# A change to a kernel

A Trainium2 kernel in raw Bass. Each change is traced through the code before it is run; then its result is given, and at the end why.

## The inputs

From the reference program:

~~~python
D_MODEL = 2048
BATCH = 1
SEQ = 256
DEPTH = 2
PLE_DIM = 256
D_FF = 4 * D_MODEL
NORM_EPS = 1e-6
ROPE_THETA = 500000.0
ROPE_FRACTION = 4
QBLK = 128
A_WIDTH = D_MODEL // 2
A_DV = 128
A_HEADS = A_WIDTH // A_DV
A_DC = A_DV // 2
A_IN = 3 * A_WIDTH
DIFF_SUBLN_EPS = 1e-5
B_WIDTH = D_MODEL // 2
B_HEAD = 64
B_HEADS = B_WIDTH // B_HEAD
DECAY_LORA = max(32, int(round(1.8 * D_MODEL ** 0.5 / 32)) * 32)
AAA_LORA = max(32, int(round(1.8 * D_MODEL ** 0.5 / 32)) * 32)
GATE_LORA = max(32, int(round(0.6 * D_MODEL ** 0.8 / 32)) * 32)
B_IN = 3 * B_WIDTH + DECAY_LORA + AAA_LORA + GATE_LORA
LNX_EPS = 64e-5
AB_IN = A_IN + B_IN
C_HEADS = 16
C_HEAD_DIM = D_MODEL // C_HEADS
C_KV_HEADS = 4
C_REP = C_HEADS // C_KV_HEADS
C_WIDTH = C_HEADS * C_HEAD_DIM
IDX_HEADS = 16
IDX_DIM = 64
TOPK_MAX = 256
LN_EPS = 1e-6
C_IN = C_WIDTH + 2 * C_KV_HEADS * C_HEAD_DIM + IDX_HEADS * IDX_DIM + IDX_DIM + IDX_HEADS
kernel_name = 'hybrid_diffattn_rwkv7_dsa_block'
~~~

The reference program's inputs, by name, type and shape:

~~~text
x: float32 [1, 256, 2048]
p: float32 [2, 1, 256, 256]
positions: int32 [1, 256]
mix_pre_g: float32 [2, 2048]
mix_post_g: float32 [2, 2048]
mlp_pre_g: float32 [2, 2048]
mlp_post_g: float32 [2, 2048]
w_mlp_up: float32 [2, 2048, 8192]
w_mlp_down: float32 [2, 8192, 2048]
w_ple_proj: float32 [2, 256, 2048]
w_ple_gate: float32 [2, 2048, 2048]
ple_post_g: float32 [2, 2048]
ab_w_in: float32 [1, 2048, 6592]
ab_w_out: float32 [1, 2048, 2048]
diff_lq1: float32 [1, 64]
diff_lk1: float32 [1, 64]
diff_lq2: float32 [1, 64]
diff_lk2: float32 [1, 64]
diff_subln_g: float32 [1, 128]
rwkv_mu: float32 [1, 3520]
rwkv_w0: float32 [1, 1024]
rwkv_w2: float32 [1, 96, 1024]
rwkv_a0: float32 [1, 1024]
rwkv_a2: float32 [1, 96, 1024]
rwkv_g2: float32 [1, 256, 1024]
rwkv_k_k: float32 [1, 1024]
rwkv_k_a: float32 [1, 1024]
rwkv_r_k: float32 [1, 16, 64]
rwkv_lnx_g: float32 [1, 1024]
rwkv_lnx_b: float32 [1, 1024]
c_w_in: float32 [1, 2048, 4176]
c_w_out: float32 [1, 2048, 2048]
idx_k_g: float32 [1, 64]
idx_k_b: float32 [1, 64]
~~~

## The kernel

This version passes the check below. Parts that the changes do not touch are left out, as marked.

~~~python
from contextlib import ExitStack, contextmanager
import math
import numpy as np
import concourse.bass as bass
from concourse import mybir
F32 = mybir.dt.float32
F32R = mybir.dt.float32r
BF16 = mybir.dt.bfloat16
I32 = mybir.dt.int32
ALU = mybir.AluOpType
ACT = mybir.ActivationFunctionType
AX = mybir.AxisListType
P = 128
T = 256
TT = T // P
D = 2048
KT = D // P
# ... lines 18 to 40 left out
def plan_slabs(plan):
    base, s = {}, 0
    for st in plan:
        parts = {"ab": (("ab_in", 13), ("ab_out", 4)), "c": (("c_in", 9), ("c_out", 4))}.get(
            st, ((st, 32),) if st.startswith("mlp") else ((st, 4),))
        for name, n in parts:
# ... lines 47 to 51 left out
        self.eng, self.sem, self.n, self.extra = eng, sem, 0, 0
# ... lines 53 to 63 left out
def build(nc, A, plan=FULL):
# ... lines 65 to 67 left out
    def sem(name):
        if name not in sems:
            sems[name] = ctx.enter_context(nc.semaphore(name))
        return sems[name]
# ... lines 72 to 78 left out
    psum = ctx.enter_context(nc.psum_tensor("psum", [P, 8 * 512], F32))
    bank = [psum[:, i * 512:(i + 1) * 512] for i in range(8)]
    h = at("h", [P, TT, D], F32, 0)
    uTh = at("uTh", [P, KT, T], F32R, 16)
    uTl = at("uTl", [P, KT, T], F32R, 32)
# ... lines 84 to 100 left out
    gpre = at("gpre", [P, 4, KT], F32, 119.375)
# ... lines 102 to 142 left out
    av = at("av", [P, TT, BW], F32, 191.5)
    gv = [at(f"gv{tt}", [P, BW], F32, (179.5, 199.5)[tt]) for tt in range(TT)]
    kkv = at("kkv", [P, TT, BW], F32, 16)
    zprev_v = at("zprev_v", [P, TT, W], F32, 24)
    mu_v = at("mu_v", [P, W], F32, 28)
    kk0 = za[:, :, AW:3 * AW].rearrange("p t (f c) -> p t f c", f=2)[:, :, :, 0:W]
    p_kk = at("p_kk", [P, BW], F32, 199.5)
    kk_sq = at("kk_sq", [P, BW], F32, 199.5)
    w2 = at("w2", [P, BW], F32, 0)
    a2 = at("a2", [P, BW], F32, 4)
    g2 = at("g2", [P, 2, BW], F32, 8)
    p_ka = at("p_ka", [P, BW], F32, 48)
    p_rk = at("p_rk", [P, BW], F32, 52)
    lnx_g = at("lnx_g", [P, BW], F32, 72)
    lnx_b = at("lnx_b", [P, BW], F32, 76)
    rkr = at("rkr", [P, TT, BW], F32, 56)
    loraT = at("loraT", [P, 4, T], F32, 203.5)
    ex1 = [at(f"ex1{tt}", [P, BW], F32, (92, 100)[tt]) for tt in range(TT)]
    ex2 = [at(f"ex2{tt}", [P, BW], F32, (84, 104)[tt]) for tt in range(TT)]
    ex3 = [at(f"ex3{tt}", [P, BW], F32, (80, 108)[tt]) for tt in range(TT)]
    bon = at("bon", [P, TT, B_HEADS], F32, 118)
    nrm = at("nrm", [P, TT, B_HEADS], F32, 118.125)
    WL = at("WL", [P, 8, 4], F32, 118.25)
    XA = [at("XA0", [P, 4, 8, P], F32, 80), at("XA1", [P, 5, 8, P], F32, 124)]
    AR = (slice(0, 4, 3), slice(0, 5, 4))
    XT = [[XA[tt][:, (i, (0, 1, 3, 4)[i])[tt]] for i in range(4)] for tt in range(TT)]
    MT = [at(f"MT{tt}", [P, 16, CH], F32, (96, 108)[tt]) for tt in range(TT)]
    Ti = [at(f"Ti{tt}", [P, 16, CH], F32, (100, 0)[tt]) for tt in range(TT)]
    Y1 = [at(f"Y1{tt}", [P, 16, CH], F32, (104, 4)[tt]) for tt in range(TT)]
    NT = at("NT", [P, TT, 16, CH], F32, 16)
    PT = at("PT", [P, TT, 16, CH], F32, 24)
    QT = at("QT", [P, TT, 16, CH], F32, 32)
    TTi = at("TTi", [P, TT, 16, CH], F32, 40)
    Xs = at("Xs", [P, BW], F32, 183.5)
    Us = at("Us", [P, BW], F32, 187.5)
    ST = at("ST", [P, 2, 8, CH], F32, 203.5)
    sq0 = at("sq0", [P, BW], F32, 40)
    GAIN = {"ab_in": 0, "c_in": 1, "mlp0": 2, "mlp1": 3}
    def w_chunks(w, Q):
        v = w.rearrange("(Q q k p) n -> Q q p k n", q=4, k=4, p=P)
        return [v[Q, q] for q in range(4)]
    order = []
    for st_ in plan:
        order += {"ab": ["ab_in", "ab_out"], "c": ["c_in", "c_out"]}.get(st_, [st_])
    width = lambda st: C_W if st == "c_in" else W
    nxt = {a: (order[i + 1] if i + 1 < len(order) else None) for i, a in enumerate(order)}
    prv = {a: (order[i - 1] if i else None) for i, a in enumerate(order)}
    read_out = {"ab_in": ("ev_ab_in", 1, 12), "ab_out": ("m_out", 1, 3), "c_in": ("ev_c_in", 1, 8),
                "c_out": ("m_out", 1, 3), "mlp0": ("ev_dn", 1, 15), "mlp1": ("ev_dn", 1, 15),
                "ple0": ("ev_ple", 1, 3), "ple1": ("ev_ple", 1, 3)}
    updates = lambda st: st != order[0] and not st.endswith("_out")
    counts = {"m_sq": lambda st: 0 if st.endswith("_in") else 8,
              "m_out": lambda st: 4 if st.endswith("_out") else 0,
              "h_ready": lambda st: 8 if updates(st) else 0, "m_last": lambda st: 2 if updates(st) else 0,
              "m_gained": lambda st: 6 if updates(st) else 0, "rstd_m": lambda st: 2 if updates(st) else 0,
              "gpost": lambda st: 0 if st.endswith("_in") else 16,
              "tile_mm": lambda st: 0 if st.endswith("_in") else 1,
              "tile_out": lambda st: 0 if st.endswith("_in") else 1,
              "tile_ev": lambda st: 1 if st.startswith("ple") else 0,
              "ev_ab_in": lambda st: 0, "ev_c_in": lambda st: 0,
# ... lines 203 to 211 stand in the diff
        counts[kind] = lambda st, n_=n_: n_ if st.startswith("ple") else 0
    def mark(kind, st, v):
        before = order[:order.index(st)] if st in order else order
        return sem(kind), sum(counts[kind](a) for a in before) + v
    landed = [sem(f"landed{q}") for q in range(4)]
    hi_ready, lo_ready = sem("hi_ready"), sem("lo_ready")
    mm_used = sem("mm_used")
    def load_slab(sp, s, w, col, n, first=False):
        for q in range(4):
            if not first:
                sp.wait_ge(mm_used, 4 * s - 3 + q)
            sp.dma_start(raw[:, q, :, 0:n], w[q][:, :, bass.ds(col, n)]).then_inc(landed[q], 16)
    def split_hi(act, s, q, n=W):
        act.wait_ge(landed[q], 16 * (s + 1))
        act.activation(whi[:, q, :, 0:n], raw[:, q, :, 0:n], ACT.Copy).then_inc(hi_ready, 1)
    def split_lo(dve, s, q, n=W):
        dve.wait_ge(hi_ready, 4 * s + q + 1)
        dve.tensor_tensor(wlo[:, q, :, 0:n], raw[:, q, :, 0:n], whi[:, q, :, 0:n].bitcast(F32),
                          ALU.subtract).then_inc(lo_ready, 1)
    def mm_chunk(pe, q, par_, n, tiles, lhs):
        for k in range(4):
            for tt in tiles:
                o = bank[2 * par_ + tt][:, 0:n]
                xh = lhs[0][:, 4 * q + k, tt * P:(tt + 1) * P]
                xl = lhs[1][:, 4 * q + k, tt * P:(tt + 1) * P]
                hi, lo = whi[:, q, k, 0:n], wlo[:, q, k, 0:n]
                pe.matmul(o, xh, hi, start=(q == 0 and k == 0), stop=False)
                pe.matmul(o, xh, lo, start=False, stop=False)
                last = pe.matmul(o, xl, hi, start=False, stop=(q == 3 and k == 3))
        return last
    def mm_slab(pe, s, par_, n=W, free=None, before=None, lhs=(uTh, uTl)):
        if free:
            pe.wait_ge(*free)
        for q in range(4):
            if before:
                before(q)
            pe.wait_ge(lo_ready, 4 * s + q + 1)
            mm_chunk(pe, q, par_, n, range(TT), lhs).then_inc(mm_used, 1)
    def mm_last_slab(pe, s, par_, free, before=None, lhs=(uTh, uTl)):
        pe.wait_ge(*free)
        for q in range(2):
            pe.wait_ge(lo_ready, 4 * s + q + 1)
            mm_chunk(pe, q, par_, W, range(TT), lhs).then_inc(mm_used, 1)
        if before:
            before()
        pe.wait_ge(lo_ready, 4 * s + 4)
        mm_chunk(pe, 2, par_, W, (0,), lhs)
        mm_chunk(pe, 3, par_, W, (0,), lhs).then_inc(sem("tile_mm"), 1)
        for q in (2, 3):
            mm_chunk(pe, q, par_, W, (1,), lhs).then_inc(mm_used, 1)
    def T_pe(pe, st, src, ready, b):
        for pr in range(2):
            g = 2 * b + pr
            if g >= 4:
                pe.wait_ge(*mark("xT_lo", st, g - 3))
            if g == 3 and st == order[0]:
                pe.wait_ge(sem("gpre_ready"), 1)
            if g == 3 and st.startswith("ple"):
                pe.wait_ge(*mark("pT", st, 1))
            for kk in range(2):
                for tt in range(TT):
                    if pr == 0 and kk == 0:
                        pe.wait_ge(*ready(tt, b))
                    c = (2 * pr + kk) * P
                    last = pe.transpose(bank[4 + g % 4][:, (2 * kk + tt) * P:(2 * kk + tt + 1) * P],
                                        src(tt, b)[:, c:c + P], ident[:])
            last.then_inc(sem("xT"), 1)
    def T_act(act, st, b, gain=None):
        for pr in range(2):
            g = 2 * b + pr
            act.wait_ge(*mark("xT", st, g + 1))
            for kk in range(2):
                k = 2 * g + kk
                sc = 1.0 if gain is None else gpre[:, gain, k:k + 1]
                last = act.activation(uTh[:, k, :], bank[4 + g % 4][:, kk * T:(kk + 1) * T], ACT.Copy, scale=sc)
            last.then_inc(sem("xT_hi"), 1)
    def T_dve(dve, st, b, gain=None):
        for pr in range(2):
            g = 2 * b + pr
            dve.wait_ge(*mark("xT_hi", st, g + 1))
            for kk in range(2):
                k = 2 * g + kk
                x = bank[4 + g % 4][:, kk * T:(kk + 1) * T]
                if gain is None:
                    last = dve.tensor_tensor(uTl[:, k, :], x, uTh[:, k, :].bitcast(F32), ALU.subtract)
                else:
                    last = dve.scalar_tensor_tensor(out=uTl[:, k, :], in0=x, scalar=gpre[:, gain, k:k + 1],
                                                    in1=uTh[:, k, :].bitcast(F32), op0=ALU.mult,
                                                    op1=ALU.subtract)
            last.then_inc(sem("xT_lo"), 1)
    def pe_first(pe, st, s, par_, src, ready, n=W, free=None):
        T_pe(pe, st, src, ready, 0)
        def before(q):
            for b in (q + 1,) if q < 3 else ():
                T_pe(pe, st, src, ready, b)
            pe.wait_ge(*mark("xT_lo", st, 2 * q + 2))
        mm_slab(pe, s, par_, n, free, before)
    def act_first(act, st, s, n, gain, squares=None):
        first = st == order[0]
        for b in range(4):
            if not first and b == 0:
                split_hi(act, s, 2, n)
            T_act(act, st, b, gain)
            if first:
                split_hi(act, s, b, n)
            if squares and b:
                squares(b - 1)
            if not first and b == 1:
                split_hi(act, s, 3, n)
        if squares:
            squares(3)
# ... lines 323 to 329 stand in the diff
        return bank[pair + j][:, 0:2 * P].rearrange("p (i c) -> p i c", c=P), slice(4 * b + 2 * j, 4 * b + 2 * j + 2), t
# ... lines 331 to 365 stand in the diff
        def run(q, tt, ks):
# ... lines 367 to 374 stand in the diff
                pe.matmul(o, xh, hi, start=(q == 0 and k == 0), stop=False)
                pe.matmul(o, xh, lo, start=False, stop=False)
# ... lines 377 to 425 stand in the diff
        tail_dve(dve, prev, 0)
        m_last(dve, prev, 0)
# ... lines 428 to 451 stand in the diff
            dve.wait_ge(*mark("h_sq", st, 8))
            rstd_from(dve, link, hss[:], rstd_h[:], D, NORM_EPS).then_inc(sem("rstd"), 1)
    def tail_act(act, st, tt, early=True):
        s = base[st] + {"mlp": 31, "ple": 3}.get(st[:3], 3)
        x, mb = bank[2 * (s % 2) + tt][:], m[:, tt, 3 * W:4 * W]
        done = (mm_used, 4 * s + 4) if tt else mark("tile_mm", st, 1)
        kept = st.endswith("_out")
        def squared(src):
            square(act, src, ssq[:, tt, 3:4], *mark("m_sq", st, 7 + tt))
        if early:
            if kept:
                act.wait_ge(*done)
                squared(x)
            elif st.startswith("ple"):
                act.wait_ge(*done)
                act.activation(gate[:, tt, :], x, ACT.Sigmoid).then_inc(sem("ev_ple" if tt else "tile_ev"), 1)
        if not early or tt == 0:
            if kept:
                act.activation(mb, x, ACT.Copy).then_inc(sem("m_out" if tt else "tile_out"), 1)
            else:
                act.wait_ge(*tile_final(st, tt))
                squared(mb)
    def tile_final(st, tt):
        if tt == 0:
            return mark("tile_out", st, 1)
        name, v = {"mlp": ("ev_dn", 16), "ple": ("gated", 4)}.get(st[:3], ("m_out", 4))
        return mark(name, st, v)
    def tail_dve(dve, st, tt):
        if st.endswith("_out"):
            return
        y = m[:, tt, 3 * W:4 * W]
        if st.startswith("mlp"):
            s = base[st] + 31
            dve.wait_ge(*((mm_used, 4 * s + 4) if tt else mark("tile_mm", st, 1)))
            last = dve.tensor_tensor(y, y, bank[2 * (s % 2) + tt][:], ALU.add)
        else:
            dve.wait_ge(*(mark("ev_ple", st, 4) if tt else mark("tile_ev", st, 1)))
            dve.wait_ge(*mark("emb", st, 4))
            last = dve.tensor_tensor(y, gate[:, tt, :], bank[6 + tt][:], ALU.mult)
        last.then_inc(sem(("ev_dn" if st.startswith("mlp") else "gated") if tt else "tile_out"), 1)
    def m_last(dve, st, tt):
        dve.wait_ge(*mark("gpost", st, 16))
        dve.wait_ge(*tile_final(st, tt))
        dve.tensor_tensor(mg[:, tt, :], m[:, tt, 3 * W:4 * W], gpost[:, 3 * W:4 * W],
                          ALU.mult).then_inc(sem("m_last"), 1)
    def tail_base_dve(dve, link, st):
        dve.wait_ge(*mark("m_sq", st, 6))
        link(dve.tensor_reduce(ssb[:], ssq[:, :, 0:3], AX.X, ALU.add))
        link(dve.tensor_scalar(ssb[:], ssb[:], -1.0 / D, -NORM_EPS, ALU.mult, ALU.add))
    RSQRT_MAGIC = 2667178300.0
    RSQRT_STEPS = tuple(3.0 * 2.0 ** e for e in (-26 / 27, -8 / 9, -2 / 3))
    def rstd_tile(dve, link, st, prev, tt):
        x, y, t = rstd_m[:, tt:tt + 1], nwt[:, 0, 0:1], nwt[:, 1, 0:1]
        dve.wait_ge(*mark("m_sq", prev, 7 + tt))
        link(dve.tensor_scalar(x, ssq[:, tt, 3:4], -1.0 / D, ssb[:, tt:tt + 1], ALU.mult, ALU.add))
        link(dve.tensor_scalar(y.bitcast(I32), x.bitcast(I32), 1, None, ALU.logical_shift_right))
        link(dve.tensor_scalar(y.bitcast(I32), y.bitcast(I32), -1.0, RSQRT_MAGIC, ALU.mult, ALU.add))
        for i, c in enumerate(RSQRT_STEPS):
            link(dve.scalar_tensor_tensor(out=t, in0=y, scalar=x, in1=y, op0=ALU.mult, op1=ALU.mult))
            last = dve.scalar_tensor_tensor(out=y if i < 2 else x, in0=t, scalar=c, in1=y, op0=ALU.add, op1=ALU.mult)
# ... lines 512 to 517 left out
    def h_update(dve, st, tt, b):
        dve.wait_ge(*(mark("m_gained", st, 2 * b + tt + 1) if b < 3 else mark("m_last", st, tt + 1)))
        x = m[:, tt, b * W:(b + 1) * W] if b < 3 else mg[:, tt, :]
        dve.scalar_tensor_tensor(out=h_src(tt, b), in0=x, scalar=rstd_m[:, tt:tt + 1], in1=h_src(tt, b),
                                 op0=ALU.mult, op1=ALU.add).then_inc(sem("h_ready"), 1)
# ... lines 523 to 565 left out
    def x_first(dve, link, st, s, n, gain):
        for b in range(4):
            T_dve(dve, st, b, gain)
# ... lines 569 to 574 left out
    def free_of(st, i):
        if i >= 2:
            return mark(read_out[st][0], st, read_out[st][1] * (i - 1))
        if prv[st] is None:
            return None
        name, by, v = read_out[prv[st]]
        return mark(name, prv[st], by * (v + i))
# ... lines 582 to 604 left out
        both = lambda x: (x[..., 0:CH], x[..., CH:P])
# ... lines 606 to 629 left out
    def act_setup(act):
        act.wait_ge(sem("gpre_T"), 1)
        act.activation(gpre[:], bank[7][:, 0:4 * KT], ACT.Copy).then_inc(sem("gpre_ready"), 1)
# ... lines 633 to 635 left out
    def step(fn, eng, s, st, nn, done, n=None, mid=None, skip=False, tail=False):
# ... lines 637 to 660 left out
    def T_mlp_split(eng, l, Q, j, high):
        eng.wait_ge(*mark("hT" if high else "hT_hi", f"mlp{l}", 4 * Q + j + 1))
        for pr in range(2):
            k = 4 * j + 2 * pr
            x = bank[4 + 2 * (j % 2) + pr][:]
            if high:
                last = eng.activation(hTh[:, k:k + 2, :], x, ACT.Copy)
            else:
                last = eng.tensor_tensor(hTl[:, k:k + 2, :], x, hTh[:, k:k + 2, :].bitcast(F32), ALU.subtract)
        last.then_inc(sem("hT_hi" if high else "hT_lo"), 1)
    def mlp_pe(pe, l, Q):
        st = f"mlp{l}"
# ... lines 673 to 698 left out
    def mlp_act(act, l, Q):
        st = f"mlp{l}"
        first = isinstance(Q, int) and Q == 0
        final = isinstance(Q, int) and Q == 3
        for r in range(8):
            s, j, par_ = base[st] + 8 * Q + r, r % 4, (base[st] + r) % 2
            def relu():
                act.wait_ge(mm_used, 4 * s + 4)
                if first and r == 0:
                    act.wait_ge(*mark("rstd", st, 1))
                for tt in range(TT):
                    last = act.activation(hid[:, j % 2, tt, :], bank[2 * par_ + tt][:], ACT.Relu,
                                          scale=rstd_h[:, tt:tt + 1])
# ... lines 712 to 718 left out
            step(split_hi, act, s, st, W,
                 relu if r < 4 else squares if final else None, skip=first and r == 0, tail=final and r == 7,
                 mid=(lambda: T_mlp_split(act, l, Q, 3, True)) if r == 4 else None)
    def mlp_dve(dve, l, Q):
        st = f"mlp{l}"
        first = isinstance(Q, int) and Q == 0
        final = isinstance(Q, int) and Q == 3
        for r in range(8):
# ... lines 727 to 733 left out
            def add():
                dve.wait_ge(mm_used, 4 * s + 4)
# ... lines 736 to 748 left out
    def ple_pe(pe, l):
        st = f"ple{l}"
        def emb(j):
            if j:
                pe.wait_ge(*mark("gated", f"ple{l}", j))
# ... lines 754 to 757 left out
            last.then_inc(sem("emb"), 1)
# ... lines 759 to 767 left out
    def ple_act(act, l):
        st = f"ple{l}"
        act.wait_ge(*mark("pT_mm", st, 1))
        act.activation(pT[:], bank[7][:], ACT.Copy).then_inc(sem("pT"), 1)
        act_tiled_first(act, st, base[st], W, None)
        for j in range(4):
            s = base[st] + j
            def sigmoid():
                act.wait_ge(mm_used, 4 * s + 4)
# ... lines 777 to 779 left out
                act.wait_ge(*mark("gated", f"ple{l}", j + 1))
                for tt in range(TT):
                    square(act, m[:, tt, j * W:(j + 1) * W], ssq[:, tt, j:j + 1], *mark("m_sq", st, 2 * j + tt + 1))
            step(split_hi, act, s, st, W if j < 3 else next_width(st), sigmoid, skip=(j == 0), tail=(j == 3))
    def ple_dve(dve, link, l):
        st = f"ple{l}"
        dve_tiled_first(dve, link, st, base[st], W, None)
        for j in range(4):
            s = base[st] + j
            def gated():
                dve.wait_ge(*mark("ev_ple", f"ple{l}", j + 1))
                dve.wait_ge(*mark("emb", f"ple{l}", j + 1))
# ... lines 792 to 794 left out
                last.then_inc(sem("gated"), 1)
            step(split_lo, dve, s, st, W if j < 3 else next_width(st), gated, skip=(j == 0), tail=(j == 3))
    OUT_CHUNKS = (((0, 0), (0, 1), (1, 0), (1, 1)), ((0, 2), (0, 3), (1, 2), (1, 3)))
    def out_keep_act(act, st, j, done):
        s = base[st] + j
        act.wait_ge(mm_used, done)
        if j == 0:
            act.wait_ge(*mark("xT", st, 8))
        for tt in range(TT):
            square(act, bank[2 * (s % 2) + tt][:], ssq[:, tt, j:j + 1], *mark("m_sq", st, 2 * j + tt + 1))
        for tt in range(TT):
            last = act.activation(m[:, tt, j * W:(j + 1) * W], bank[2 * (s % 2) + tt][:], ACT.Copy)
        last.then_inc(sem("m_out"), 1)
    def out_act(act, st):
        s = base[st]
        if st == "ab_out":
# ... lines 811 to 814 left out
            split_hi(act, s, 2)
            split_hi(act, s, 3)
            T_act(act, st, 2)
            T_act(act, st, 3)
            split_hi(act, s + 1, 0)
            split_hi(act, s + 1, 1)
            split_hi(act, s + 1, 2)
            split_hi(act, s + 1, 3)
            out_keep_act(act, st, 0, 4 * s + 6)
            split_hi(act, s + 2, 0)
            split_hi(act, s + 2, 1)
# ... lines 826 to 828 left out
        for j in range(2 if st == "ab_out" else 0, 4):
            step(split_hi, act, s + j, st, W if j < 3 else next_width(st),
# ... lines 831 to 859 left out
    def out_pair_pe(pe, st, src, ready):
        T_pe(pe, st, src, ready, 0)
        for v in range(2):
            for q in range(4):
# ... lines 864 to 872 left out
                pe.wait_ge(*mark("xT_lo", st, 2 * kc + 2))
                pe.wait_ge(lo_ready, 4 * (base[st] + v) + q + 1)
                for k in range(4):
                    for tt in range(TT):
                        o = bank[2 * (s % 2) + tt][:]
                        xh = uTh[:, 4 * kc + k, tt * P:(tt + 1) * P]
                        xl = uTl[:, 4 * kc + k, tt * P:(tt + 1) * P]
# ... lines 880 to 883 left out
                last.then_inc(mm_used, 1)
# ... lines 885 to 907 left out
    def tr_out(eng, name, outs, banks, me):
        for g, (o, rows, c0, c1) in enumerate(outs):
            if g % 2 == me:
                eng.wait_ge(sem(f"{name}_tr"), g + 1)
                x = bank[banks[g % len(banks)]][0:rows, c0:c1]
                ins = eng.activation(o, x, ACT.Copy) if me == 0 else eng.tensor_copy(o, x)
# ... lines 914 to 927 left out
        for tt in range(TT):
# ... lines 929 to 942 left out
    def rope(dve, link, x, tt, f0, half, tmp):
# ... lines 944 to 952 left out
        link(dve.tensor_tensor(x1, t[0], t[1], ALU.subtract))
# ... lines 954 to 957 left out
    ab_cols = [c if dst is za else A_IN + c for dst, c, _ in ab_slabs]
# ... lines 959 to 961 left out
    def ab_in_pe(pe):
        st, b = "ab_in", base["ab_in"]
        ev = sem("ev_ab_in")
        for i, (_, _, n) in enumerate(ab_slabs):
# ... lines 966 to 983 left out
    def ab_in_act(act):
        st, b = "ab_in", base["ab_in"]
        act_first(act, st, b, W, GAIN[st], x_squares(act, st))
        for i, (dst, col, n) in enumerate(ab_slabs):
            s, hd = b + i, i - H0
            if i:
                split_hi(act, s, 2, n)
                if 1 <= hd <= A_HEADS:
                    head_out_act(act, hd - 1)
                split_hi(act, s, 3, n)
# ... lines 994 to 998 left out
            if i + 1 < N_AB:
                nn = ab_slabs[i + 1][2]
                split_hi(act, s + 1, 0, nn)
                if i - 10 in range(TT):
                    lora_out_act(act, i - 10)
                split_hi(act, s + 1, 1, nn)
            if i == 0:
                act.wait_ge(*mark("rstd", st, 1))
            act.wait_ge(mm_used, 4 * s + 4)
            for tt in range(TT):
                last = act.activation(dst[:, tt, col:col + n], bank[2 * (s % 2) + tt][:, 0:n], ACT.Copy,
                                      scale=rstd_h[:, tt:tt + 1])
# ... lines 1011 to 1031 left out
    def ab_in_pool(pool):
# ... lines 1033 to 1041 left out
        for i, (_, col, n) in enumerate(ab_slabs[R0:]):
# ... lines 1043 to 1049 left out
            slot, c = i % 2, slice(col, col + n)
            before, mu_ = shift_at(i)
            if i == LAST:
                pool.wait_ge(mm_used, 4 * (base["ab_in"] + N_AB))
# ... lines 1054 to 1056 left out
    def shift_rows(eng, i):
        _, col, n = ab_slabs[R0 + i]
        slot, c = i % 2, slice(col, col + n)
        done, before = sem(f"shifted{slot}"), shift_at(i)[0]
# ... lines 1061 to 1077 left out
        for tt in range(TT):
# ... lines 1079 to 1093 left out
        for tt in range(TT):
# ... lines 1095 to 1103 left out
    def lora_params_pool(pool):
        pool.wait_ge(mm_used, 4 * (base["ab_in"] + N_AB) - 3)
# ... lines 1106 to 1108 left out
    def mix_dve(dve, link, i):
        _, col, n = ab_slabs[R0 + i]
# ... lines 1111 to 1114 left out
        before, mu_ = shift_at(i)
        z, d = zb[:, :, col:col + n], before[:, :, 0:n]
        link(dve.tensor_tensor(d, d, z, ALU.subtract))
# ... lines 1118 to 1124 left out
        last = rope(dve, link, x, tt, 0, HALF_A, rt)
# ... lines 1126 to 1129 left out
    def ab_in_dve(dve, link):
        st, b = "ab_in", base["ab_in"]
        x_first(dve, link, st, b, W, GAIN[st])
        for i, (_, _, n) in enumerate(ab_slabs):
# ... lines 1134 to 1168 left out
            if i == 2:
                dve.wait_ge(sem("lam_exp"), 1)
                link(dve.tensor_tensor(lam[:, 2:3], lam[:, 1:2], lam[:, 0:1], ALU.subtract))
# ... lines 1172 to 1178 left out
    PARTS3 = ((0, slice(0, P), 1), (1, slice(P, 3 * P), 2))
# ... lines 1180 to 1188 left out
    def head_transposes_act(act, hd):
        act.wait_ge(sem("qk_tr"), hd + 1)
        act.activation(qkT[:], bank[4], ACT.Copy).then_inc(sem("qkT"), 1)
    def head_scores_pe(pe, hd):
# ... lines 1193 to 1196 left out
        for tt, cols, _ in PARTS3:
            for c in range(2):
                r = slice(c * A_DC, (c + 1) * A_DC)
# ... lines 1200 to 1202 left out
    def head_mask_dve(dve, link, hd):
# ... lines 1204 to 1211 left out
        for tt, cols, _ in PARTS3:
# ... lines 1213 to 1215 left out
    def head_exp_act(act, hd):
# ... lines 1217 to 1219 left out
        for tt, cols, _ in PARTS3:
# ... lines 1221 to 1224 left out
    def head_weights_dve(dve, link, hd):
# ... lines 1226 to 1231 left out
        for tt, cols, _ in PARTS3:
# ... lines 1233 to 1248 left out
    def head_weights_act(act, hd):
        act.wait_ge(sem("a_wT_tr"), hd + 1)
        act.activation(atT[:], bank[7][:, 0:3 * P], ACT.Copy).then_inc(sem("a_wT"), 1)
    def head_values_pe(pe, hd):
        pe.wait_ge(sem("a_wT"), hd + 1)
        for tt, _, n in PARTS3:
# ... lines 1255 to 1258 left out
    def head_out_act(act, hd):
        act.wait_ge(sem("a_pv"), hd + 1)
        act.activation(za[:, :, hd * P:(hd + 1) * P], bank[5][:, 0:T], ACT.Copy).then_inc(sem("a_y"), 1)
# ... lines 1262 to 1273 left out
        for tt in range(TT):
# ... lines 1275 to 1288 left out
    def lora_out_act(act, tt):
        act.wait_ge(sem("lora_tr"), tt + 1)
        t = slice(tt * P, (tt + 1) * P)
        b2 = bank[7].rearrange("p (j t) -> p j t", j=4)
        act.activation(loraT[0:LW, 0:2, t], b2[0:LW, 0:2, :], ACT.Copy)
        act.activation(loraT[:, 2:4, t], b2[:, 2:4, :], ACT.Copy).then_inc(sem("lora_T"), 1)
# ... lines 1295 to 1303 left out
        for tt in range(TT):
# ... lines 1305 to 1309 left out
        for tt in range(TT):
# ... lines 1311 to 1329 left out
    half = lambda i: slice(CH * i, CH * i + CH)
    head = lambda p_, s_: slice(P * p_ + CH * s_, P * p_ + CH * s_ + CH)
# ... lines 1332 to 1345 left out
    def rwkv_pool(pool):
        pool.wait_ge(mm_used, 4 * (base["ab_in"] + N_AB))
        pool.dma_start(lnx_g[:], A["rwkv_lnx_g"][0].partition_broadcast(P)).then_inc(sem("lnx_in"), 16)
        pool.dma_start(lnx_b[:], A["rwkv_lnx_b"][0].partition_broadcast(P)).then_inc(sem("lnx_in"), 16)
        for tt in range(TT):
# ... lines 1351 to 1393 left out
    def gate_pe(pe, tt, hf, b):
        if tt + hf == 0:
            pe.wait_ge(sem("g2_in"), 16)
        o, c, t = bank[b], slice(hf * 512, hf * 512 + 512), slice(tt * P, (tt + 1) * P)
# ... lines 1398 to 1447 left out
        tt, h_ = c // 2, c % 2
# ... lines 1449 to 1458 left out
        tt, h_ = c // 2, c % 2
# ... lines 1460 to 1467 left out
        tt, h_ = c // 2, c % 2
# ... lines 1469 to 1486 left out
        tt, h_ = c // 2, c % 2
# ... lines 1488 to 1578 left out
    def rwkv_act(act):
# ... lines 1580 to 1582 left out
        act.activation(ex1[0][:], sums(4), ACT.Exp, scale=dec).then_inc(sem("ex"), 1)
        act.activation(ex2[0][:], sums(4), ACT.Exp, scale=-dec).then_inc(sem("ex"), 1)
        act.wait_ge(sem("cum"), 2)
        act.activation(ex1[1][:], sums(6), ACT.Exp, scale=dec).then_inc(sem("ex"), 1)
        act.wait_ge(sem("cum"), 3)
        act.activation(ex3[0][:], sums(0), ACT.Exp, scale=dec).then_inc(sem("ex"), 1)
        act.activation(ex2[1][:], sums(6), ACT.Exp, scale=-dec).then_inc(sem("ex"), 1)
        act.wait_ge(sem("cum"), 4)
        act.activation(ex3[1][:], sums(2), ACT.Exp, scale=dec).then_inc(sem("ex"), 1)
# ... lines 1592 to 1608 left out
        prologue(split_hi, act, "ab_out")
# ... lines 1610 to 1613 left out
    def x_out_of(act, tt):
        for g in range(8):
            act.wait_ge(sem("x_tr"), 8 * tt + g + 1)
            act.activation(x_outs[tt][g].rearrange("p k t -> p (k t)"), bank[XB[tt][g % len(XB[tt])]],
                           ACT.Copy).then_inc(sem("x_out"), 1)
    def gate_out(act, tt, hf, b):
        act.wait_ge(sem("rw_gm"), 2 * tt + hf + 1)
        act.activation(gv[tt][:, hf * 512:hf * 512 + 512], bank[b], ACT.Copy).then_inc(sem("rw_g"), 1)
    def decay_out(act, tt, b, dec):
        act.wait_ge(sem("cum"), tt + 5)
        act.activation(WL[:, :, 2 * tt:2 * tt + 2], bank[b][:, 0:16].rearrange("p (a c) -> p a c", c=2), ACT.Exp,
                       scale=dec).then_inc(sem("ex"), 1)
# ... lines 1626 to 1628 left out
    def x_out_act(act, c):
        act.wait_ge(sem("x_mm"), c + 1)
        for s_ in range(2 if c == 3 else 1):
            act.activation(Xs[half(c % 2), 512 * s_:512 * s_ + 512], bank[X_BANK[c // 2] + s_][half(c % 2), :],
                           ACT.Copy).then_inc(sem(f"x_out{s_}"), 1)
    def u_out_act(act, c):
        for s_ in range(2 if c == 3 else 1):
            act.wait_ge(sem("u_mm"), 2 * c + 1 + s_)
            act.activation(Us[half(c % 2), 512 * s_:512 * s_ + 512], bank[X_BANK[c // 2] + s_][half(c % 2), :],
                           ACT.Copy).then_inc(sem(f"u_out{s_}"), 1)
    def y_out_act(act, tt):
        act.wait_ge(sem("y_mm"), tt + 1)
        act.activation(zb[:, tt, 0:BW].rearrange("p (a s c) -> p s a c", s=2, c=CH),
                       pair_of(Y_BANK).rearrange("p (s a c) -> p s a c", s=2, c=CH), ACT.Copy).then_inc(sem("y_out"), 1)
# ... lines 1643 to 1652 left out
        for tt in range(TT):
# ... lines 1654 to 1752 left out
    def out_norm_dve(dve, link, tt, k):
        y, s = rv[:, tt, :], nrm[:, tt, :]
        by_head = lambda x: x.rearrange("p (h c) -> p h c", c=BH)
        y3, sq = by_head(y), by_head((sq0, Xs)[tt][:])
# ... lines 1757 to 1763 left out
        if k == 2:
            dve.wait_ge(sem("y_sq"), tt + 1)
            link(dve.tensor_reduce(s, sq, AX.X, ALU.add))
# ... lines 1767 to 1769 left out
        if k >= 4:
            b = k - 4
            dve.wait_ge(sem("gated_y"), 4 * tt + 4)
            c, hd = slice(b * W, (b + 1) * W), slice(b * B_HEADS // 2, (b + 1) * B_HEADS // 2)
# ... lines 1774 to 1806 left out
    def c_side_pe(pe, t):
# ... lines 1808 to 1820 left out
        if T_UNITS <= t < T_UNITS + nu // 2:
            for i in (2 * (t - T_UNITS), 2 * (t - T_UNITS) + 1):
# ... lines 1823 to 1828 left out
                for j in range(2):
                    r = slice(64 * j, 64 * j + 64)
# ... lines 1831 to 1833 left out
        for n, (i, _, t_tr, b) in enumerate(qk_blocks):
# ... lines 1835 to 1848 left out
    def c_side_act(act, t):
        if t == T_QI:
            for g in range(4):
                act.wait_ge(sem("qi_tr"), g + 1)
                act.activation(qiT[:, 2 * g:2 * g + 2, :], bank[4 + g], ACT.Copy).then_inc(sem("qi_out"), 1)
        if t == T_QI + 1:
            act.wait_ge(sem("qi_tr"), 5)
            act.activation(kiT[:], bank[4][:, 0:T], ACT.Copy).then_inc(sem("qi_out"), 1)
# ... lines 1857 to 1866 left out
        for n, (i, _, t_tr, b) in enumerate(qk_blocks):
            if t == t_tr:
                for g in range(2):
                    act.wait_ge(sem("qc_tr"), 2 * n + g + 1)
                    o = kTc[:, 2 * g:2 * g + 2, :] if n == 0 else qTc[:, 4 * (n - 1) + 2 * g:4 * (n - 1) + 2 * g + 2, :]
                    act.activation(o, bank[b + g], ACT.Copy).then_inc(sem("qc_out"), 1)
    def c_side_dve(dve, link, t):
# ... lines 1874 to 1902 left out
        for n, (i, t_rope, _, _) in enumerate(qk_blocks):
# ... lines 1904 to 1916 left out
        if T_UNITS <= t < T_UNITS + nu // 2:
            for i in (2 * (t - T_UNITS), 2 * (t - T_UNITS) + 1):
# ... lines 1919 to 1921 left out
                for j in range(2):
                    w_, sc, y = wis[:, tt, 2 * hp + j:2 * hp + j + 1], score[:, tt, 0:nk], rl_[:, i % 2, j, 0:nk]
                    if hp + j == 0:
                        dve.tensor_scalar(sc, y, w_, None, ALU.mult).then_inc(added, 1)
                    else:
                        dve.scalar_tensor_tensor(out=sc, in0=y, scalar=w_, in1=sc, op0=ALU.mult,
                                                 op1=ALU.add).then_inc(added, 1)
                    dve.wait_ge(added, 2 * i + j + 1)
        if t - T_TOPK in range(4 * TT):
            tt, part = (t - T_TOPK) // 4, (t - T_TOPK) % 4
            nk = (tt + 1) * P
            sc, ca = score[:, tt, 0:nk], causal[:, T - nk:T]
            if part == 0:
                link(dve.tensor_tensor(sc, sc, ca, ALU.add))
            for _ in range(TOPK // 32):
                link(dve.max(m8[:], sc))
                link(dve.match_replace(sc, m8[:], sc, TAKEN))
            if part == 3:
                link(dve.tensor_scalar(mb[:, tt, 0:nk], sc, TAKEN / 2, NEG, ALU.is_gt, ALU.mult))
                link(dve.tensor_tensor(mb[:, tt, 0:nk], mb[:, tt, 0:nk], ca, ALU.add))
    def c_in_pe(pe):
        st, b = "c_in", base["c_in"]
# ... lines 1944 to 1961 left out
    def c_in_act(act):
        st, b = "c_in", base["c_in"]
        act_tiled_first(act, st, b, c_slabs[0][1], GAIN[st])
        def keep(i):
            if i == 0:
                act.wait_ge(*mark("rstd", st, 1))
            act.wait_ge(mm_used, 4 * (b + i) + 4)
            col, n = c_slabs[i]
            for tt in range(TT):
                last = act.activation(zc[:, tt, col:col + n], bank[2 * ((b + i) % 2) + tt][:, 0:n], ACT.Copy,
                                      scale=rstd_h[:, tt:tt + 1])
            last.then_inc(sem("ev_c_in"), 1)
        c_in_side(split_hi, lambda t: c_side_act(act, t), act, st, keep)
    def c_in_dve(dve, link):
        st, b = "c_in", base["c_in"]
# ... lines 1977 to 2020 left out
    def c_act(act):
        for i in range(nu + 3):
# ... lines 2023 to 2032 left out
            if 0 <= i - 3 < nu:
# ... lines 2034 to 2037 left out
                for j in range(2):
                    hd = 2 * hp + j
                    last = act.activation(zc[:, tt, hd * P:(hd + 1) * P], bank[6 + u % 2][:, j * P:(j + 1) * P],
                                          ACT.Copy, scale=rlc[:, u % 4, j:j + 1])
# ... lines 2042 to 2088 left out
    def _(sp):
# ... lines 2090 to 2092 left out
        for st in order:
# ... lines 2094 to 2096 left out
                up = A["w_mlp_up"][l]
                down = A["w_mlp_down"][l]
                def quarter(Q, first):
                    for j in range(4):
                        load_slab(sp, b + 8 * Q + j, w_chunks(up, 0), Q * 4 * W + j * W, W, first and j == 0)
                    for j in range(4):
                        load_slab(sp, b + 8 * Q + 4 + j, w_chunks(down, Q), j * W, W)
                quarter(0, b == 0)
                with sp.Fori(1, 4) as Q:
                    quarter(Q, False)
            elif st.startswith("ple"):
                for j in range(4):
                    load_slab(sp, b + j, w_chunks(A["w_ple_gate"][int(st[-1])], 0), j * W, W, b + j == 0)
            elif st == "ab_in":
                for i, c in enumerate(ab_cols):
                    if i == 0:
                        for q in range(4):
                            c4 = slice(q * W, (q + 1) * W)
                            sp.dma_start(h[:, :, c4], A["x"][0].rearrange("(t p) d -> p t d", p=P)[:, :, c4])\
                                .then_inc(sem(f"x_in{q}"), 16)
                            sp.dma_start(raw[:, q, :, :], w_chunks(mats[st], 0)[q][:, :, c:c + W])\
                                .then_inc(landed[q], 16)
                        continue
                    load_slab(sp, b + i, w_chunks(mats[st], 0), c, ab_slabs[i][2], b + i == 0)
            elif st == "c_in":
                w = w_chunks(mats[st], 0)
                for i, (col, n) in enumerate(c_slabs):
                    load_slab(sp, b + i, w, col, n, b + i == 0)
            else:
                if st == "ab_out":
                    shift_rows(sp, LAST)
                    sp.wait_ge(sem("a_rms"), 1)
                    sp.wait_ge(sem("gated_y"), 8)
                for j in range(4):
                    if st == "ab_out" and j < 2:
                        for q in range(4):
                            jj, kc = OUT_CHUNKS[j][q]
                            sp.wait_ge(mm_used, 4 * (b + j) - 3 + q)
                            sp.dma_start(raw[:, q, :, :], w_chunks(mats[st], 0)[kc][:, :, jj * W:(jj + 1) * W])\
                                .then_inc(landed[q], 16)
                            if j == 1:
                                c4 = slice(q * W, (q + 1) * W)
                                sp.wait_ge(sem("tt1"), 6)
                                sp.dma_start(h[:, :, c4], A["x"][0].rearrange("(t p) d -> p t d", p=P)[:, :, c4])\
                                    .then_inc(sem("x_back"), 16)
                    else:
                        load_slab(sp, b + j, w_chunks(mats[st], 0), j * W, W)
        for tt in range(TT):
            for b in range(4):
                sp.wait_ge(*mark("h_ready", "end", 4 * tt + b + 1))
                c4 = slice(b * W, (b + 1) * W)
                sp.dma_start(A["out"][0, tt * P:(tt + 1) * P, c4], h[:, tt, c4]).then_inc(sem("stored"), 16)
        sp.wait_ge(sem("stored"), 128)
    @block.gpsimd
    def _(pool):
        pool_setup(pool)
        for st in order:
            if st == "ab_in":
                ab_in_pool(pool)
                rwkv_pool(pool)
# ... lines 2157 to 2163 stand in the diff
                    .then_inc(sem("ple_in"), 16)
            if updates(st) and prv[st]:
                h_gain_pool(pool, st, prv[st])
            if st == "c_in":
                c_pool(pool)
# ... lines 2169 to 2175 stand in the diff
    def _(act):
        act_setup(act)
        for st in order:
            if st.startswith("mlp"):
                l = int(st[-1])
                act_tiled_first(act, st, base[st], W, GAIN[st])
                mlp_act(act, l, 0)
                with act.Fori(1, 3) as Q:
                    mlp_act(act, l, Q)
                mlp_act(act, l, 3)
            elif st.startswith("ple"):
                ple_act(act, int(st[-1]))
            elif st == "ab_in":
                ab_in_act(act)
                rwkv_act(act)
            elif st == "c_in":
                c_in_act(act)
                c_act(act)
            else:
                out_act(act, st)
        for tt in range(TT):
            tail_act(act, end, tt, True)
            if tt:
                tail_act(act, end, tt, False)
    @block.vector
    def _(dve):
        link = Link(dve, sem("dve_chain"))
        dve_setup(dve, link)
        for st in order:
            if st.startswith("mlp"):
                l = int(st[-1])
                dve_tiled_first(dve, link, st, base[st], W, GAIN[st])
                mlp_dve(dve, l, 0)
                with dve.Fori(1, 3) as Q:
                    mlp_dve(dve, l, Q)
                mlp_dve(dve, l, 3)
            elif st.startswith("ple"):
                ple_dve(dve, link, int(st[-1]))
            elif st == "ab_in":
                ab_in_dve(dve, link)
                rwkv_dve(dve, link)
            elif st == "c_in":
                c_in_dve(dve, link)
                c_dve(dve, link)
            else:
                out_dve(dve, link, st)
        tail_base_dve(dve, link, end)
        for tt in range(TT):
            tail_dve(dve, end, tt)
            m_last(dve, end, tt)
            rstd_tile(dve, link, "end", end, tt)
            for b in range(4):
                h_update(dve, "end", tt, b)
    @block.tensor
    def _(pe):
        pe.wait_ge(sem("consts"), 1)
        pe.wait_ge(sem("gpre_in"), 32)
        pe.transpose(bank[7][:, 0:4 * KT], g_rows[:], ident[0:4 * KT, 0:4 * KT]).then_inc(sem("gpre_T"), 1)
        for st in order:
            if st.startswith("mlp"):
# ... lines 2236 to 2238 left out
            elif st.startswith("ple"):
# ... lines 2240 to 2249 left out
def kernel(**inputs):
# ... lines 2251 to 2254 left out
    for name, a in inputs.items():
        a = np.ascontiguousarray(a)
        arrays[f"in_{name}"] = a
        A[name] = nc.dram_tensor(f"in_{name}", a.shape, mybir.dt.from_np(a.dtype), kind="ExternalInput").ap()
    A["out"] = nc.dram_tensor("out_0", (1, T, D), F32, kind="ExternalOutput").ap()
# ... lines 2260 to 2262 left out
~~~

## The check

Each version is built for the chip and then run in the instruction-level simulator with its race detector on. The run must end, and the outputs must be finite and agree with the reference within bounds. A version can fail by a data race, a semaphore race, a deadlock, NaN or inf, wrong values, a read of memory that it has not written, or a refusal by the build. The simulator fills memory that was never written with NaN and refuses most reads of bytes that still belong to an earlier tile. The race detector takes semaphore waits and drains, with what follows from them, as order. Queue order serves between TensorE's matmuls and transposes, except in the row-tile case below; on another engine it does not order a compute instruction's write after an earlier compute instruction's read, whatever the distance. It also counts as data races, when nothing orders them, two engines on one PSUM bank and 32-partition quadrant, reads included; two matmuls from different row tiles of one tiling mode into one bank and quadrant; and two Pool instructions in which different Q7 cores both read or both write the same 16 partitions, the cores being counted from each operand's start partition. A wait on an engine's compute instruction covers its earlier compute instructions. Most reads of SBUF or PSUM bytes last written under another tensor's name are refused, padding included.

## Change 1, to the kernel above

~~~diff
--- before.py
+++ after.py
@@ -203,9 +203,10 @@
               "h_sq": lambda st: 8 if st in GAIN else 0, "rstd": lambda st: 1 if st in GAIN else 0}
     tiled = lambda st: st != order[0] and not st.endswith("_out")
     ops_of = lambda st: (4 if st in GAIN else 2) if tiled(st) else 1
+    handed = lambda st, g: ops_of(st) * min(g, 4) + max(g - 4, 0)
     counts["xT"] = lambda st: 8
     for kind in ("xT_hi", "xT_lo"):
-        counts[kind] = lambda st: 8 * ops_of(st)
+        counts[kind] = lambda st: handed(st, 8)
     for kind in ("sq_done", "hT", "hT_hi", "hT_lo", "ev_up", "ev_dn"):
         counts[kind] = lambda st: 16 if st.startswith("mlp") else 0
     for kind, n_ in (("gated", 4), ("emb", 4), ("ev_ple", 4), ("ple_in", 32), ("pT_mm", 1), ("pT", 1)):
@@ -323,7 +324,7 @@
     GROUPS = ((0, 0), (0, 1), (1, 0), (1, 1), (0, 2), (1, 2), (0, 3), (1, 3))
     def G_part(st, g, j):
         tt, b = GROUPS[g]
-        ops, pair = ops_of(st), 4 + 2 * (g // 2 % 2)
+        ops, pair = ops_of(st), 4 + 2 * (g % 2)
         t = slice(tt * P, (tt + 1) * P)
         if ops == 4:
             return bank[pair + j % 2][:, j // 2 * P:(j // 2 + 1) * P], 4 * b + j, t
@@ -331,35 +332,53 @@
     def G_pe(pe, st, g):
         tt, b = GROUPS[g]
         ops = ops_of(st)
-        if g % 2 or g >= 4:
-            pe.wait_ge(*mark("xT_lo", st, ops * (g if g % 2 else g - 2)))
+        if g >= 2:
+            pe.wait_ge(*mark("xT_lo", st, handed(st, (1, 2, 3, 3, 4, 4)[g - 2])))
         if g == 2 and st.startswith("ple"):
             pe.wait_ge(*mark("pT", st, 1))
         pe.wait_ge(*mark("h_ready", st, g + 1))
         for i in range(4):
-            x, _, _ = G_part(st, g, i if ops == 4 else i // 2)
-            x = x if ops == 4 else x[:, i % 2]
+            if g < 4:
+                x, _, _ = G_part(st, g, i if ops == 4 else i // 2)
+                x = x if ops == 4 else x[:, i % 2]
+            else:
+                x = bank[g][:, i * P:(i + 1) * P]
             last = pe.transpose(x, h_src(tt, b)[:, i * P:(i + 1) * P], ident[:])
         last.then_inc(sem("xT"), 1)
     def G_high(act, st, g, gain):
-        ops = ops_of(st)
         act.wait_ge(*mark("xT", st, g + 1))
-        for j in range(ops):
-            if j >= 2:
-                act.wait_ge(*mark("xT_lo", st, ops * g + j - 1))
-            x, k, t = G_part(st, g, j)
-            sc = 1.0 if gain is None else gpre[:, gain, k:k + 1]
-            act.activation(uTh[:, k, t], x, ACT.Copy, scale=sc).then_inc(sem("xT_hi"), 1)
+        if g < 4:
+            for j in range(ops_of(st)):
+                if j >= 2:
+                    act.wait_ge(*mark("xT_lo", st, handed(st, g) + j - 1))
+                x, k, t = G_part(st, g, j)
+                sc = 1.0 if gain is None else gpre[:, gain, k:k + 1]
+                act.activation(uTh[:, k, t], x, ACT.Copy, scale=sc).then_inc(sem("xT_hi"), 1)
+            return
+        tt, b = GROUPS[g]
+        t, x = slice(tt * P, (tt + 1) * P), bank[g].rearrange("p (i c) -> p i c", c=P)
+        if gain is None:
+            last = act.activation(uTh[:, 4 * b:4 * b + 4, t], x, ACT.Copy)
+        else:
+            for i in range(4):
+                last = act.activation(uTh[:, 4 * b + i, t], x[:, i, :], ACT.Copy, scale=gpre[:, gain, 4 * b + i:4 * b + i + 1])
+        last.then_inc(sem("xT_hi"), 1)
     def G_low(dve, st, g, gain):
-        ops = ops_of(st)
-        for j in range(ops):
-            dve.wait_ge(*mark("xT_hi", st, ops * g + j + 1))
-            x, k, t = G_part(st, g, j)
-            if gain is None:
-                last = dve.tensor_tensor(uTl[:, k, t], x, uTh[:, k, t].bitcast(F32), ALU.subtract)
+        tt, b = GROUPS[g]
+        t = slice(tt * P, (tt + 1) * P)
+        for j in range(ops_of(st) if g < 4 else 1):
+            dve.wait_ge(*mark("xT_hi", st, handed(st, g) + j + 1))
+            if g < 4:
+                parts = (G_part(st, g, j),)
             else:
-                last = dve.scalar_tensor_tensor(out=uTl[:, k, t], in0=x, scalar=gpre[:, gain, k:k + 1],
-                                                in1=uTh[:, k, t].bitcast(F32), op0=ALU.mult, op1=ALU.subtract)
+                x = bank[g].rearrange("p (i c) -> p i c", c=P)
+                parts = ((x, slice(4 * b, 4 * b + 4), t),) if gain is None else [(x[:, i, :], 4 * b + i, t) for i in range(4)]
+            for x, k, t in parts:
+                if gain is None:
+                    last = dve.tensor_tensor(uTl[:, k, t], x, uTh[:, k, t].bitcast(F32), ALU.subtract)
+                else:
+                    last = dve.scalar_tensor_tensor(out=uTl[:, k, t], in0=x, scalar=gpre[:, gain, k:k + 1],
+                                                    in1=uTh[:, k, t].bitcast(F32), op0=ALU.mult, op1=ALU.subtract)
             last.then_inc(sem("xT_lo"), 1)
     def pe_tiled_first(pe, st, s, par_, n, free):
         ops = ops_of(st)
@@ -367,8 +386,11 @@
             for k in ks:
                 if k == 0:
                     pe.wait_ge(lo_ready, 4 * s + q + 1)
-                if k % (4 // ops) == 0:
-                    pe.wait_ge(*mark("xT_lo", st, ops * GROUPS.index((tt, q)) + k * ops // 4 + 1))
+                g = GROUPS.index((tt, q))
+                if g < 4 and k % (4 // ops) == 0:
+                    pe.wait_ge(*mark("xT_lo", st, handed(st, g) + k * ops // 4 + 1))
+                if g >= 4 and k == 0:
+                    pe.wait_ge(*mark("xT_lo", st, handed(st, g + 1)))
                 t = slice(tt * P, (tt + 1) * P)
                 o, xh, xl = bank[2 * par_ + tt][:, 0:n], uTh[:, 4 * q + k, t], uTl[:, 4 * q + k, t]
                 hi, lo = whi[:, q, k, 0:n], wlo[:, q, k, 0:n]
@@ -377,49 +399,43 @@
                 last = pe.matmul(o, xl, hi, start=False, stop=(q == 3 and k == 3))
             return last
         G_pe(pe, st, 0)
+        G_pe(pe, st, 1)
         pe.wait_ge(*free)
-        run(0, 0, (0, 1, 2))
-        G_pe(pe, st, 1)
-        run(0, 0, (3,))
+        run(0, 0, range(4))
         run(1, 0, (0, 1, 2))
         G_pe(pe, st, 2)
+        G_pe(pe, st, 3)
         run(1, 0, (3,))
-        run(0, 1, (0, 1, 2))
-        G_pe(pe, st, 3)
-        run(0, 1, (3,)).then_inc(mm_used, 1)
-        run(1, 1, (0, 1, 2))
+        run(0, 1, range(4)).then_inc(mm_used, 1)
         G_pe(pe, st, 4)
-        run(1, 1, (3,)).then_inc(mm_used, 1)
-        run(2, 0, (0, 1, 2))
         G_pe(pe, st, 5)
-        run(2, 0, (3,))
-        run(2, 1, (0, 1, 2))
+        run(1, 1, range(4)).then_inc(mm_used, 1)
         G_pe(pe, st, 6)
-        run(2, 1, (3,)).then_inc(mm_used, 1)
-        run(3, 0, (0, 1, 2))
         G_pe(pe, st, 7)
-        run(3, 0, (3,))
+        run(2, 0, range(4))
+        run(2, 1, range(4)).then_inc(mm_used, 1)
+        run(3, 0, range(4))
         run(3, 1, range(4)).then_inc(mm_used, 1)
     def act_tiled_first(act, st, s, n, gain):
         prev = prv[st]
         tail_act(act, prev, 0)
         split_hi(act, s, 1, n)
-        G_high(act, st, 0, gain)
         tail_act(act, prev, 1, True)
-        G_high(act, st, 1, gain)
+        for g in (0, 1):
+            G_high(act, st, g, gain)
         tail_act(act, prev, 1, False)
         split_hi(act, s, 2, n)
+        split_hi(act, s, 3, n)
         for g in (2, 3):
             G_high(act, st, g, gain)
-        split_hi(act, s, 3, n)
-        for gs, sq in (((4,), (0, 1)), ((5,), (2, 3)), ((6,), (4, 5)), ((7,), (6,)), ((), (7,))):
-            for g in gs:
-                G_high(act, st, g, gain)
+        for gs, sq in (((4, 5), range(4)), ((6, 7), (4, 5)), ((), (6, 7))):
             if st in GAIN:
                 for g in sq:
                     tt, b = GROUPS[g]
                     act.wait_ge(*mark("h_ready", st, g + 1))
                     square(act, h_src(tt, b), hss[:, tt, b:b + 1], *mark("h_sq", st, g + 1))
+            for g in gs:
+                G_high(act, st, g, gain)
     def dve_tiled_first(dve, link, st, s, n, gain):
         prev = prv[st]
         tail_base_dve(dve, link, prev)
@@ -428,24 +444,24 @@
         rstd_tile(dve, link, st, prev, 0)
         for g in (0, 1):
             h_update(dve, st, *GROUPS[g])
-        G_low(dve, st, 0, gain)
         tail_dve(dve, prev, 1)
+        for g in (0, 1):
+            G_low(dve, st, g, gain)
         split_lo(dve, s, 1, n)
-        G_low(dve, st, 1, gain)
         rstd_tile(dve, link, st, prev, 1)
-        h_update(dve, st, *GROUPS[2])
-        h_update(dve, st, *GROUPS[3])
-        G_low(dve, st, 2, gain)
-        h_update(dve, st, *GROUPS[4])
+        for g in (2, 3):
+            h_update(dve, st, *GROUPS[g])
+        for g in (2, 3):
+            G_low(dve, st, g, gain)
+        for g in (4, 5):
+            h_update(dve, st, *GROUPS[g])
         split_lo(dve, s, 2, n)
-        G_low(dve, st, 3, gain)
-        h_update(dve, st, *GROUPS[5])
-        G_low(dve, st, 4, gain)
+        for g in (4, 5):
+            G_low(dve, st, g, gain)
         m_last(dve, prev, 1)
-        h_update(dve, st, *GROUPS[6])
-        G_low(dve, st, 5, gain)
+        for g in (6, 7):
+            h_update(dve, st, *GROUPS[g])
         split_lo(dve, s, 3, n)
-        h_update(dve, st, *GROUPS[7])
         for g in (6, 7):
             G_low(dve, st, g, gain)
         if gain is not None:
@@ -2157,7 +2173,7 @@
             if st.startswith("ple"):
                 l = int(st[-1])
                 if prv[st]:
-                    pool.wait_ge(*mark("xT_lo", prv[st], 8 * ops_of(prv[st])))
+                    pool.wait_ge(*mark("xT_lo", prv[st], handed(prv[st], 8)))
                 pool.dma_start(wple[:], A["w_ple_proj"][l].rearrange("(k p) n -> p k n", p=P))\
                     .then_inc(sem("ple_in"), 16)
                 pool.dma_start(pin[:], A["p"][l, 0].rearrange("(t p) n -> p t n", p=P))\
@@ -2169,7 +2185,7 @@
             if not st.endswith("_in"):
                 g = {"ab_out": A["mix_post_g"][0], "c_out": A["mix_post_g"][1], "mlp0": A["mlp_post_g"][0],
                      "mlp1": A["mlp_post_g"][1], "ple0": A["ple_post_g"][0], "ple1": A["ple_post_g"][1]}[st]
-                pool.wait_ge(*mark("xT_lo", st, 8 * ops_of(st)))
+                pool.wait_ge(*mark("xT_lo", st, handed(st, 8)))
                 pool.dma_start(gpost[:], g.partition_broadcast(P)).then_inc(sem("gpost"), 16)
         h_gain_pool(pool, "end", end)
     @block.scalar
~~~

### Trace

1. The diff, in order.
- Counts: `handed(st, g) = ops_of(st) * min(g, 4) + max(g - 4, 0)`; `xT_hi` and `xT_lo` become `handed(st, 8)` per stage.
- `G_part`: bank pair `4 + 2 * (g % 2)` instead of `4 + 2 * (g // 2 % 2)`; PSUM banks 4 to 7.
- `G_pe`: waits changed; groups 4 to 7 each go to `bank[g]`. The `pT` wait stays at g == 2.
- `G_high`, `G_low`: groups 4 to 7 increment once each; `uTh`, `uTl`.
- `pe_tiled_first`: waits in `run` and the order of `G_pe` calls; `mm_used`.
- `act_tiled_first`, `dve_tiled_first`: order of splits, groups, tails and updates.
- Pool: the two `xT_lo` totals use `handed(..., 8)`.

2. Counts. With ops 4 (stages in `GAIN`), groups 0 to 3 give 16 and groups 4 to 7 give 4, total 20. With ops 2 (ple), 8 + 4 = 12. With ops 1 (out or first stage), 4 + 4 = 8, which equals the 8 increments of `T_act` and `T_dve` over four b and two pr. In `G_low`, `last.then_inc(sem("xT_lo"), 1)` stands inside the j loop, which makes one trip for g >= 4. `G_high` ends with one `last.then_inc(sem("xT_hi"), 1)`. The totals agree with the increments, and both Pool waits follow the new total.

3. Bank reuse inside one stage. g0 uses banks 4,5; g1 6,7; g2 4,5; g3 6,7; g4 to g7 banks 4, 5, 6, 7. The waits for g = 2 to 7 are `handed` of 1, 2, 3, 3, 4, 4. Group 2 waits for 4 of `xT_lo` with ops 4 (group 0 read); group 3 for 8; groups 4 and 5 for 12 (group 2 read); groups 6 and 7 for 16 (group 3 read). `G_low` waits on `xT_hi` before reading, so the ScalarE reads are covered as well. Closed within the stage.

4. Two readers in one bank. ScalarE and VectorE must not meet in one bank and quadrant, reads included, as the Trainium skill's PSUM page states. For ops 4, part j uses `bank[pair + j % 2]`, and j >= 2 waits for `handed(st, g) + j - 1` of `xT_lo`: part 2 waits for part 0, part 3 for part 1. For ops 2 the two parts sit in different banks. For g >= 4 VectorE begins after the group's single `xT_hi`. In consecutive groups 0 and 1 the pairs differ. Closed.

5. Does moving group 1 to banks 6,7 collide with the `pT` copy in a ple stage? ScalarE runs `act.activation(pT[:], bank[7][:], ACT.Copy)` at the head of `ple_act`, and the `pT` wait on TensorE comes only at g == 2. Group 1 waits for `h_ready` 2. VectorE issues that update after `rstd_tile(dve, link, st, prev, 0)`, which waits for `m_sq` 7 of the previous stage. ScalarE gives `m_sq` 7 in `tail_act(act, prev, 0)`, later on its queue than the `pT` copy, and a wait on a compute instruction covers its engine's earlier compute instructions. The chain closes it without the `pT` wait.

6. Does group 1 collide with the tail of a previous stage? Take prev = mlp. `tail_dve` reads `bank[2 * (s % 2) + tt]`, banks 0 to 3 only. For an out stage, `tail_dve` returns and the ScalarE tail reads the same low banks. No overlap.

7. Take prev = ple. `tail_dve` reads the embedding product: `last = dve.tensor_tensor(y, gate[:, tt, :], bank[6 + tt][:], ALU.mult)`. Tile 0 reads bank 6, tile 1 reads bank 7. In `dve_tiled_first` the order after the change is `rstd_tile(..., 0)`, then `for g in (0, 1): h_update(dve, st, *GROUPS[g])`, then `tail_dve(dve, prev, 1)`. So `h_ready` reaches 2 before the read of bank 7 is issued.
TensorE runs `G_pe(pe, st, 0)` and `G_pe(pe, st, 1)` back to back. For g = 1 the test `if g >= 2` is false, so no `xT_lo` wait is made; the only wait is `mark("h_ready", st, 2)`. `pair = 4 + 2 * 1 = 6`, and with ops 4 the transposes i = 1 and 3 write `bank[7]` columns 0:128 and 128:256. No wait orders these after VectorE's read of bank 7; `pe.wait_ge(*free)` comes after both calls.

8. Was that ordered before? Group 1 then used banks 4,5, and the first user of 6,7 was group 2, which waited for `h_ready` 3. That update stands after `tail_dve(dve, prev, 1)` and after `rstd_tile(..., 1)`, so the read had finished. The new pairing removed this protection. Tile 0 is safe: `tail_dve(dve, prev, 0)` on bank 6 precedes the updates.

9. Does such a pair of stages occur? `FULL` is in left-out lines. The names `mlp0`, `ple0`, `c`, `mlp1`, `ple1` and depth 2 point to ple0 followed by `c_in`. `c_in` is not `order[0]` and does not end in `_out`; `c_in_act` calls `act_tiled_first`, so it is a tiled stage with ops 4, and `updates(st)` holds. `next_width(st)` in `ple_act` also allows for a stage after ple. Only a plan in which every ple comes last would avoid the pair, and two ple layers make that implausible.

10. Could another edge order it? TensorE needs an event that follows VectorE's read: `gated` 4, `xT_lo` or `h_ready` 3 of the new stage. Neither `G_pe` 0 nor 1 waits on one. `gated` 3 for the last embedding precedes the tail read. Since VectorE itself increments `h_ready` 2 before issuing that read, nothing places the read first. The access pair is unordered, and it is also TensorE writing and VectorE reading one bank and quadrant.

11. Deadlock in the new orders. ScalarE splits chunks 1, 2 and 3 after slabs whose loads wait for at most `mm_used` 4s, reached by the previous stage. TensorE's `run(1, 0, ...)` waits for `lo_ready` 4s + 2, given by `split_lo(dve, s, 1, n)` after `G_low` 0 and 1, whose inputs are already transposed. `G_pe` 2 and 3 need `h_ready` 3 and 4, after `m_sq` 8 from `tail_act(act, prev, 1, False)`; that needs only `tail_dve(dve, prev, 1)`. Groups 4 and 5 need `xT_lo` 12 and `h_ready` 6, both issued before `G_low` 4. `G_high` 4 and 5 come after squares needing `h_ready` 4 at most. Groups 6 and 7 need `h_ready` 7 and 8, issued after `G_low` 5; `G_high` 6 and 7 follow squares needing 6. No cycle.

12. Operands. For g >= 4 without gain, `x` is [128, 4, 128] and `uTh[:, 4 * b:4 * b + 4, t]` has the same shape. With gain, each [128, 128] part has its own [P, 1] scale. `run` waits at k == 0 for `handed(st, g + 1)`, the complete group. For g < 4 the offset `k * ops // 4 + 1` matches one increment per part. Closed.

13. Weighing. The counts, reuse within a stage and progress hold. The transition from a ple stage to `c_in` leaves the group 1 transposes into bank 7 unordered with VectorE's read of the last embedding tile. The embedding may also be overwritten, which would give wrong values, but the unordered pair stands on every schedule and the race detector should meet it first. The forecast is a data race on PSUM bank 7; the remaining doubt is the unseen plan.

Verdict before the run: it fails with a data race (chance of passing: 6 in 100).

### Result

The version failed with a data race.

~~~text
PsumBankConflict: PSUM bank conflict (core 0): DVE READ(psum) and the earlier PE WRITE(psum) both use PSUM bank 7, partitions 0-31, and nothing orders them: the earlier instruction is PE instruction #6815 and engine DVE is only synchronized with PE instructions through #6807.
Prior Instruction I-14078 :  PE Matmult out=[dt.float32@psum_set+3712:[[4096, 128], [1, 128]]] in=[dt.float32@ident_55_set:[[128, 128], [1, 128]], dt.float32@h_49_set+896:[[4096, 128], [1, 128]]] start_tensor_calc=True stop_tensor_calc=True is_transpose=True tile_size=(128, 128) tile_position=(0, 0)  update:S[xT]++1
Current Instruction I-5086 : DVE TensorTensor wait:S[emb]>=4 out=[dt.float32@m_80_set+3584:[[4096, 128], [1, 512]]] in=[dt.float32@gate_88_set+512:[[1024, 128], [1, 512]], dt.float32@psum_set+3584:[[4096, 128], [1, 512]]] op=AluOpType.mult  update:S[gated]++1
~~~

## Trying a fix

Steps 7 to 10 already found this. The DVE read at psum_set+3584 with S[emb]>=4 is `tail_dve(dve, prev, 1)` after a ple stage; PE instruction #6815 is a group 1 transpose into bank 7, offset 3712. TensorE needs a wait on `gated` 4 before group 1, for ple predecessors only.

~~~diff
--- before.py
+++ after.py
@@ -335,4 +335,6 @@
         if g >= 2:
             pe.wait_ge(*mark("xT_lo", st, handed(st, (1, 2, 3, 3, 4, 4)[g - 2])))
+        if g == 1 and prv[st].startswith("ple"):
+            pe.wait_ge(*mark("gated", prv[st], 4))
         if g == 2 and st.startswith("ple"):
             pe.wait_ge(*mark("pT", st, 1))
~~~

`gated` reaches its fourth count of the previous stage only with the tile 1 product, so the read of bank 7 ends before group 1 writes. That product needs earlier matmuls, `emb` 4 and ScalarE's sigmoid, none of which waits for the new group 0 or 1, so no cycle appears. Later increments of `gated` follow the counted ones on VectorE. No total changes. The remaining risk is a second fault in the reordered groups or in left-out lines. Chance of passing: 87 in 100.

The patched version passed the check.

The run confirms that the wait on `gated` 4 orders the tile 1 product before group 1's transposes; the patched version was not run on a chip. It cures the fault. Given up is only the overlap of group 1 with that product after a ple stage; the new banks, counts and call order stay.

## Why change 1 failed

The deciding rule is in the check and the Trainium skill's PSUM page: a TensorE write and a VectorE read must not meet in one bank and quadrant. In the passing kernel group 1 used banks 4 and 5. Banks 6 and 7 came with group 2, whose `h_ready` 3 follows the tail read. On a chip an overlap raises `PSUM_COLLISION` and spoils the read, and an early transpose overwrites the embedding product, so a chip can be harmed.

The trace in hindsight. Step 7 decided it, with steps 8 and 10.

Step 11 is false in part: "after `m_sq` 8 from `tail_act(act, prev, 1, False)`; that needs only `tail_dve(dve, prev, 1)`". For an out stage `m_sq` 8 comes from `squared(x)` in the early call, after a `mm_used` wait, and `tail_dve` returns at once. No cycle follows from this, and the patched version ran to its end.

Step 9 guessed at the left-out plan. The message settles that the pair occurs: the `gate` read with `emb` 4 and the transpose of `h` show a ple stage followed by a tiled stage. It does not name that stage. The wrong values allowed for in step 13 were not seen, since the failing run stopped at the race.

To carry over. When transposes are moved to other PSUM banks or issued earlier at a stage boundary, list the previous stage's last reads of each bank and check that the new write's wait is met only after them, for every kind of previous stage.
